# A change to a kernel

A Trainium2 kernel in raw Bass. Each change is traced through the code before it is run; then its result is given, and at the end why.

## The inputs

From the reference program:

~~~python
D_MODEL = 1024
BATCH = 1
SEQ = 256
DEPTH = 1
MIX_WIDTH = D_MODEL
CONV_CH = MIX_WIDTH // 2
RWKV_CH = MIX_WIDTH - CONV_CH
RWKV_HEAD = 64
RWKV_HEADS = RWKV_CH // RWKV_HEAD
CONV_WIDTH = 31
LORA_W = 64
LORA_A = 64
LORA_G = 128
RWKV_PROJ = 3 * RWKV_CH + LORA_W + LORA_A + LORA_G
IN_PROJ = 2 * CONV_CH + RWKV_PROJ
RWKV_SPLITS = [RWKV_CH, 2 * RWKV_CH, 3 * RWKV_CH, 3 * RWKV_CH + LORA_W, 3 * RWKV_CH + LORA_W + LORA_A]
PEER_HEADS = 8
PEER_NKEYS = 128
PEER_EXPERTS = PEER_NKEYS * PEER_NKEYS
PEER_DQ = 256
PEER_TOPK = 16
PEER_CHUNK = 128
RMS_EPS = 1e-6
LN_EPS = 1e-5
GN_EPS = 64e-5
F32 = jnp.float32
HEAD_DIM = 128
DSA_HEADS = 4
MOBA_HEADS = 4
IDX_HEADS = 8
IDX_DIM = 64
DSA_TOPK_MAX = 256
MOBA_BLOCK = 256
MOBA_TOPK = 3
D_FF = -(-8 * D_MODEL // 768) * 256
ROPE_THETA = 10000.0
EPS = 1e-6
NEG = -1e30
DSA_Q_BLOCK = 128
MOBA_Q_BLOCK = 32
DSA_W = DSA_HEADS * HEAD_DIM
MOBA_W = MOBA_HEADS * HEAD_DIM
IN_W = sum(IN_SIZES)
N_MOD = 6
def setup_inputs(seed=0):
    out = dict(first_inputs(seed))
    for name, value in second_inputs(seed + 1).items():
        if name != "x":
            out[name + "_2"] = value
    return out
def setup_inputs(seed=0):
    import zlib
    import numpy as np
    out = dict(_drawn_inputs(seed))
    spreads = {}
    factors = {'norm_mix_g': 4.509,
     'conv_dw_b': 5.268,
     'conv_ln_w': 6.759,
     'conv_ln_b': 6.914,
     'rwkv_w2': 2.905,
     'rwkv_a0': 4.147,
     'rwkv_k_k': 3.416,
     'rwkv_k_a': 3.591,
     'rwkv_gn_w': 7.424,
     'rwkv_gn_b': 7.369,
     'norm_ffn_g': 8.0,
     'g_mix_norm_2': 5.077,
     'g_ffn_norm_2': 4.07,
     'g_q_dsa_2': 8.0,
     'g_k_dsa_2': 8.0,
     'g_q_moba_2': 8.0,
     'g_k_moba_2': 8.0}
    for name, (base, spread) in spreads.items():
        noise = np.random.default_rng([zlib.crc32(name.encode()), seed]).standard_normal(out[name].shape)
        drawn = base * np.exp(spread * noise) if base else spread * noise
        out[name] = __import__('jax').numpy.asarray(drawn.astype(out[name].dtype))
    for name, factor in factors.items():
        out[name] = (out[name] * factor).astype(out[name].dtype)
    return out
~~~

## The kernel

This version passes the check below. Parts that the changes do not touch are left out, as marked.

~~~python
from contextlib import ExitStack
import numpy as np
import concourse.bass as bass
from concourse import mybir
ALU = mybir.AluOpType
ACT = mybir.ActivationFunctionType
F32 = mybir.dt.float32
U32 = mybir.dt.uint32
F32R = mybir.dt.float32r
AX_X = mybir.AxisListType.X
P = 128
D = 1024
KT = D // P
T = 256
TT = T // P
# ... lines 16 to 21 left out
HEADS, NKEYS, TOPK = 8, 128, 16
# ... lines 23 to 29 left out
RMS_EPS, LN_EPS, GN_EPS = 1e-6, 1e-5, 64e-5
# ... lines 31 to 61 left out
def shape_constants():
# ... lines 63 to 70 left out
    put("ones", 1.0)
# ... lines 72 to 98 left out
def build(nc, xT_in, vecs_in, consts_in, slots_in, experts_in, out):
    with ExitStack() as ctx:
        def sb(name, shape, dt=F32):
            return ctx.enter_context(nc.sbuf_tensor(name, shape, dt))
        def sem(name):
            return ctx.enter_context(nc.semaphore(name))
        psum = [ctx.enter_context(nc.psum_tensor(f"bank{i}", [P, 512], F32)) for i in range(8)]
        ring_at = -(-nc.sbuf_base // 32) * 32
        ring = sb("ring", [P, RING, SLOT])
        xT = sb("xT", [P, KT, T])
        uT = sb("uT", [P, KT, T])
        mixT = sb("mixT", [P, KT, T])
# ... lines 111 to 118 left out
        fgsq = sb("fgsq", [P, KT])
# ... lines 120 to 122 left out
        arena = sb("arena", [P, ARENA])
        ring_r = nc.alloc_sbuf_tensor_at("ring_r", [P, RING, SLOT], F32R, offset=ring_at)
        def area(at, *shape, rounded=False):
            n = int(np.prod(shape))
            assert at + n <= ARENA, (at, shape)
            a = arena[:, at:at + n]
            if rounded:
                a = nc.alloc_sbuf_tensor_at(f"rounded{at}", [P, n], F32R, offset=arena_at + 4 * at)[:, :]
            if len(shape) == 1:
                return a
            names = "abcde"[:len(shape)]
            kw = {k: s for k, s in zip(names[1:], shape[1:])}
            return a.rearrange(f"p ({' '.join(names)}) -> p {' '.join(names)}", **kw)
# ... lines 136 to 138 left out
        def vcol(name, j=0, n=1):
            return vec[:, VCOL[name] + j:VCOL[name] + j + n]
        ident, ones, bones = cst("ident"), cst("ones"), cst("bones")
        slot_loaded = [sem(f"slot_loaded{i}") for i in range(RING)]
        slot_used = [sem(f"slot_used{i}") for i in range(RING)]
# ... lines 144 to 155 left out
        def after(name, part=None):
# ... lines 157 to 167 left out
        seq_v, seq_a, seq_g = sem("seq_v"), sem("seq_a"), sem("seq_g")
# ... lines 169 to 178 left out
        gv_out, gv_col = sem("gv_out"), sem("gv_col")
        early_loaded, early_used = [sem(f"early_loaded{j}") for j in range(4)], sem("early_used")
        EARLY_AT = ARENA - GRING * 2 * D
# ... lines 182 to 220 left out
        def dve_mod(dve, g):
            dve.wait_ge(gv_col, g + 1)
            cols, bias = slice(16 * (g % 3), 16 * (g % 3) + 16), ("ada_b", "b_mod_2")[g // 3]
            return dve.tensor_tensor((mod1, mod2)[g // 3][:, cols], psum[MOD_BANK[g]][:, 0:16], vcol(bias, 16 * (g % 3), 16),
                                     ALU.add)
        nm_sq, nm_ms, nm_rstd, nm_n, nm_shift = (sem("nm_" + x) for x in ("sq", "ms", "rstd", "n", "shift"))
        shifted = [0]
        norms = [0]
        def inverse_root(act, dst, src, scale, eps, s, value):
            act.activation(dst, src, ACT.Ln, bias=eps, scale=scale).then_inc(s, 1)
            act.wait_ge(s, value)
            return act.activation(dst, dst, ACT.Exp, scale=-0.5)
        def act_squares(act, ready):
            for k in range(KT):
                ready(k)
                act.activation(uT[:, k, :], xT[:, k, :], ACT.Square).then_inc(nm_sq, 1)
        def pe_sum_squares(pe):
            for k in range(KT):
                pe.wait_ge(nm_sq, KT * norms[0] + k + 1)
                ins = pe.matmul(psum[0][:, 0:T], ones, uT[:, k, :], start=(k == 0), stop=(k == KT - 1))
            ins.then_inc(nm_ms, 1)
        class Norm:
            def __init__(self, gains, shifts, root=None):
                self.n, self.gains, self.shifts = norms[0], gains, shifts
                self.root = rstd[:] if root is None else root
                norms[0] += 1
            def act_rstd(self, act):
                act.wait_ge(nm_ms, self.n + 1)
                inverse_root(act, rstd[:], psum[0][:, 0:T], 1.0 / D, epsc[:, 0:1], nm_rstd,
                             2 * self.n + 1).then_inc(nm_rstd, 1)
            def act(self, act, split, rooted=False):
# ... lines 252 to 255 left out
                for k in range(KT + 2):
                    if k < KT:
                        act.wait_ge(nm_n, KT * self.n + k + 1)
                        act.activation(uT[:, k, :], uT[:, k, :], ACT.Identity,
# ... lines 260 to 266 left out
            def dve(self, dve, split):
                dve.wait_ge(nm_rstd, 2 * self.n + 2)
                for k in range(KT):
                    dve.scalar_tensor_tensor(uT[:, k, :], xT[:, k, :], self.gains[:, k:k + 1], self.root,
# ... lines 271 to 276 left out
        c_ready, c_zero, eps_ready = sem("c_ready"), sem("c_zero"), sem("eps_ready")
        vec_ready, con_ready, x_ready = sem("vec_ready"), sem("con_ready"), sem("x_ready")
        mix_norm = Norm(gain[:, 0, :], mod1[:, 0:8])
        norms[0] = 0
        with nc.Block() as block:
            @block.sync
            def _(sp):
# ... lines 284 to 286 left out
                sp.dma_start(xT[:], xT_in).then_inc(x_ready, 16)
                load_slots(sp, 1, after("ada"))
            @block.scalar
            def _(act):
                act.wait_ge(vec_ready, 16)
                act.wait_ge(c_zero, 1)
                act.activation(csil[:, 0, :, 0], vcol("c", 0, 8), ACT.Silu).then_inc(c_ready, 1)
                act.activation(csil[:, 1, :, 0], vcol("c_2", 0, 8), ACT.Silu).then_inc(c_ready, 1)
# ... lines 295 to 309 left out
            def _(dve):
                v = chain("v", dve, seq_v)
                dve.memset(csil[:], 0.0).then_inc(c_zero, 1)
                for j, e in enumerate((RMS_EPS, LN_EPS, GN_EPS, 1.0)):
# ... lines 314 to 316 left out
                v(dve.scalar_tensor_tensor(gain[:, 0, :], mod1[:, 8:16], 1.0, vcol("norm_mix_g", 0, 8), ALU.add, ALU.mult))
                dve.wait_ge(x_ready, 16)
                dve.wait_ge(con_ready, 16)
        norms[0] = 1
# ... lines 321 to 326 left out
        split_hi, split_lo, split_xhi, split_xlo = (sem("split_" + x) for x in ("hi", "lo", "xhi", "xlo"))
# ... lines 328 to 415 left out
        T2, T3, T4 = area(KEPT + 8192, CT, T), area(KEPT + 9216, CT, T), mixT[:, 4:8, :]
        def by_chunk(a):
            return a.rearrange("p c (n t) -> p c n t", n=NC)
        rw = {x: sem("rw_" + x) for x in ("xs", "th", "sg", "lora", "sigw", "a", "g", "L", "D", "sq", "ss", "nrm",
                                          "rk", "bonus", "gout", "ssmax")}
        in_mm, in_ev, in_zero, in_glu = sem("in_mm"), sem("in_ev"), sem("in_zero"), sem("in_glu")
        cv_loaded, cv_mm, cv_ev, cv_sum, cv_sub, cv_sq, cv_sd, cv_out = (
            sem(f"cv_{x}") for x in ("loaded", "mm", "ev", "sum", "sub", "sq", "sd", "out"))
# ... lines 424 to 426 left out
        win = Split([(WIN[i // 4], 512, (i % 4) * P, i) for i in range(NTILE)], KT, uT, KEPT, in_mm, buffers=4)
        with nc.Block() as block:
# ... lines 429 to 486 left out
            def _(act):
                mix_norm.act(act, win, rooted=True)
                for i in range(GLU_AT):
# ... lines 490 to 496 left out
                    else:
                        ins = act.activation(mixT[:, i - BIAS_AT, :], src, ACT.Sigmoid)
# ... lines 499 to 504 left out
                    elif i == 5:
                        for ct in range(CT):
                            act.wait_ge(rw["lora"], ct // 2 + 1)
                            half = slice((ct % 2) * T, (ct % 2 + 1) * T)
                            act.activation(T0[:, ct, :], psum[3 + ct // 2][:, half], ACT.Sigmoid,
                                           bias=vcol("rwkv_w0", ct)).then_inc(rw["sigw"], 1)
                            act.activation(T1[:, ct, :], psum[5 + ct // 2][:, half], ACT.Sigmoid,
                                           bias=vcol("rwkv_a0", ct)).then_inc(rw["a"], 1)
# ... lines 513 to 519 left out
                    elif i == 8:
                        act.wait_ge(in_zero, 4)
                        for sign in (-1, 1):
                            for ct in range(CT):
                                act.wait_ge(rw["L"], ct + 1)
                                if sign > 0:
                                    act.wait_ge(rw["D"], ct + 1)
                                act.activation(dec[:, ct, :, 1:] if sign < 0 else by_chunk(T3)[:, ct], by_chunk(T3)[:, ct],
                                               ACT.Exp, scale=sign * DECAY).then_inc(rw["D"], 1)
                    elif i == 10:
                        act.wait_ge(rw["ssmax"], 1)
                        act.activation(bv, bv, ACT.Ln).then_inc(rw["nrm"], 1)
                        act.wait_ge(rw["nrm"], 1)
                        act.activation(bv, bv, ACT.Exp, scale=-0.5).then_inc(rw["nrm"], 1)
                win.act_hi(act, NTILE - 1)
            @block.vector
            def _(dve):
                v = chain("v", dve, seq_v)
                r, k = xs[:, 0:4, :], xs[:, 4:8, :]
                def shift(first, last, evicted):
                    dve.wait_ge(in_ev, evicted)
                    v(dve.tensor_tensor(xs[:, first:last], pB[:, first:last, 0:T], pB[:, first:last, 1:T + 1], ALU.subtract))
                    for i in range(first, last):
                        ins = dve.scalar_tensor_tensor(xs[:, i, :], xs[:, i, :], vcol("rwkv_mu", i), pB[:, i, 1:T + 1],
                                                       ALU.mult, ALU.add)
# ... lines 545 to 556 left out
                for ct in range(CT):
                    dve.tensor_tensor_scan(T3[:, ct, :], cst("chunk"), T0[:, ct, :], 0.0, ALU.mult,
                                           ALU.add).then_inc(rw["L"], 1)
# ... lines 560 to 563 left out
                for ct in range(CT):
                    v(dve.tensor_scalar(T4[:, ct, :], k[:, ct, :], vcol("rwkv_k_k", ct), None, ALU.mult))
# ... lines 566 to 569 left out
                for ct in range(CT):
                    v(dve.tensor_scalar(T0[:, ct, :], T1[:, ct, :], -1.0, vcol("rwkv_k_a", ct), ALU.add, ALU.mult))
                v(dve.scalar_tensor_tensor(T0, T0, 1.0, k, ALU.add, ALU.mult))
# ... lines 573 to 582 left out
                for ct in range(CT):
                    v(dve.tensor_scalar(T2[:, ct, :], r[:, ct, :], vcol("rwkv_r_k", ct), None, ALU.mult))
# ... lines 585 to 590 left out
                dve.wait_ge(rw["D"], 2 * CT)
# ... lines 592 to 607 left out
                win.dve_lo(dve, 19)
                win.dve_lo(dve, 20)
                for ct in range(CT):
                    v(dve.scalar_tensor_tensor(bv[:, ct, :], bv[:, ct, :], vcol("rwkv_gn_b", ct), gate[:, ct, :],
# ... lines 612 to 619 stand in the diff
                    dve.wait_ge(in_mm, GLU_AT + i + 1)
                    if (GLU_AT + i) % 4 == 3 or i == CT - 1:
                        dve.sem_inc(slot_used[WIN[(GLU_AT + i) // 4] % RING], 1)
                    dve.tensor_tensor(ypad[:, i, TAPS - 1:TAPS - 1 + T], psum[(GLU_AT + i) % 3][:, 0:T], mixT[:, i, :],
# ... lines 624 to 627 left out
        flat_u, flat_m = (a[:, :, :].rearrange("p a t -> p (a t)") for a in (uT, mixT))
# ... lines 629 to 637 left out
        mean, var, squares = area(7182, T), area(7438, T), uT[:, 0:CT, :]
# ... lines 639 to 649 left out
        rc_mm, rc_ev, rc_copy, rc_y, rc_var, rc_sd = (sem(f"rc_{x}") for x in ("mm", "ev", "copy", "y", "var", "sd"))
# ... lines 651 to 679 left out
        with nc.Block() as block:
# ... lines 681 to 690 left out
            def _(pe):
# ... lines 692 to 703 left out
                def conv_sums(src):
                    for ct in range(CT):
                        ins = pe.matmul(psum[5][:, 0:T], ones, src(ct), start=(ct == 0), stop=(ct == CT - 1))
                    ins.then_inc(cv_sum, 1)
                for k, c in ORDER:
# ... lines 709 to 805 left out
                    elif (k, c) == ("RN", 2):
                        pe.wait_ge(cv_ev, CT)
                        conv_sums(lambda ct: mixT[:, ct, :])
# ... lines 809 to 835 left out
            def _(dve):
# ... lines 837 to 841 left out
                def statistics(c, part):
                    mu, vr = st[:, 0, c], st[:, 1, c]
                    wide = [P, CT, C]
                    if part == 0:
                        from_act(dve, "Y", c)
                        v(dve.tensor_reduce(mu, yn[:, c], AX_X, ALU.add))
# ... lines 848 to 852 left out
                    elif part == 3:
                        dve.tensor_reduce(vr, sq, AX_X, ALU.add).then_inc(rc_var, 1)
# ... lines 855 to 858 left out
                for k, c in ORDER:
# ... lines 860 to 874 left out
                    elif k in ("L1R", "L2R", "L3R"):
                        from_dve(dve, {"L1R": "R0", "L2R": "R1", "L3R": "R2"}[k], c)
                        ticked(dve.tensor_tensor(R[c], R[c], ps, ALU.add))
# ... lines 878 to 882 left out
                    else:
                        new, decay = Ss[(c + 1) % 2], dec[:, :, c, C:C + 1].to_broadcast([P, CT, C])
                        if c:
                            v(dve.tensor_tensor(new, Ss[c % 2], ps, ALU.add))
# ... lines 887 to 897 left out
                    elif k in ("RN", "H1", "H2", "H3") and c >= 2:
                        part = ("RN", "H1", "H2", "H3").index(k)
                        statistics(c - 1, part)
                        if (k, c) == ("H1", 2):
                            dve.wait_ge(cv_sum, 1)
                            v(dve.tensor_scalar(mean, psum[5][:, 0:T], 1.0 / CH, None, ALU.mult))
                            dve.tensor_tensor(mixT[:, 0:CT, :], mixT[:, 0:CT, :], mean.unsqueeze(1).to_broadcast([P, CT, T]),
# ... lines 905 to 916 left out
                for ct in range(CT):
                    dve.scalar_tensor_tensor(mixT[:, ct, :], mixT[:, ct, :], vcol("conv_ln_w", ct), var,
                                             ALU.mult, ALU.mult).then_inc(cv_out, 1)
                statistics(3, 4)
                for ct in range(CT):
                    dve.wait_ge(rc_mm, len(ORDER) + ct // 2 + 1)
                    v(dve.tensor_tensor(mixT[:, 4 + ct, :], psum[ct // 2][:, (ct % 2) * T:(ct % 2 + 1) * T], gate[:, ct, :],
                                        ALU.mult))
                    dve.tensor_tensor(mixT[:, 4 + ct, :], mixT[:, 4 + ct, :], bv[:, ct, :], ALU.add)
                v(dve_mod(dve, 2))
                v(dve.scalar_tensor_tensor(gain[:, 1, :], mod1[:, 32:40], 1.0, vcol("norm_ffn_g", 0, 8), ALU.add, ALU.mult))
            @block.scalar
            def _(act):
                def roots_of(c):
                    act.wait_ge(rc_var, c + 1)
                    act.activation(st[:, 2, c], st[:, 1, c], ACT.Ln, bias=epsc[:, 2:3], scale=1.0 / C).then_inc(rc_sd, 1)
                    act.wait_ge(rc_sd, 2 * c + 1)
                    act.activation(st[:, 2, c], st[:, 2, c], ACT.Exp, scale=-0.5).then_inc(rc_sd, 1)
                def conv_out(ct):
# ... lines 936 to 938 left out
                    act.activation(mixT[:, ct, :], psum[6 + ct % 2][:, 0:T], ACT.Identity,
                                   bias=vcol("conv_dw_b", ct)).then_inc(cv_ev, 1)
                act.preload_act_table_set("natural_log_exp_and_others")
                for k, c in ORDER:
# ... lines 943 to 959 left out
                    elif (k, c) == ("V1", 2):
                        act.wait_ge(cv_sub, 1)
                        act.activation(squares, mixT[:, 0:CT, :], ACT.Square).then_inc(cv_sq, 1)
# ... lines 963 to 973 left out
                for ct in range(CT):
                    act.activation(mixT[:, ct, :], mixT[:, ct, :], ACT.Silu, bias=vcol("conv_ln_b", ct))
        if STOP == "rwkv":
            return
        def residual_split(tag, name, tiles, kts, rhs, at, width=512, **how):
            s0 = SLOTS[name][0]
            return Split([(s0 + s, width, col, i) for i, (s, col) in enumerate(tiles)], kts, rhs, at, sem(tag + "_mm"),
                         **how)
        def residual_block(tag, name, tiles, rhs, gates, load, at, width=512, kts=KT, buffers=6, x_split=None,
                           squares=True, early_rows=False, split=None, following=None):
            ev = sem(tag + "_ev")
# ... lines 985 to 987 left out
            with nc.Block() as block:
# ... lines 989 to 1001 left out
                def _(act):
# ... lines 1003 to 1010 left out
                    for i in range(len(tiles)):
# ... lines 1012 to 1015 left out
                        if squares:
                            act.wait_ge(ev, i + 1)
                            act.activation(uT[:, i, :], xT[:, i, :], ACT.Square).then_inc(nm_sq, 1)
                @block.vector
                def _(dve):
# ... lines 1021 to 1026 left out
                    for i, (s, _) in enumerate(tiles):
# ... lines 1028 to 1032 left out
                        dve.scalar_tensor_tensor(xT[:, i, :], psum[i][:, 0:T], gates[:, i:i + 1], xT[:, i, :],
                                                 ALU.mult, ALU.add).then_inc(ev, 1)
# ... lines 1035 to 1037 left out
        residual_block("o1", "w_out", eight, mixT, mod1[:, 16:24], (after("ada_b"), after("w_out")), 0, early_rows=True)
# ... lines 1039 to 1041 left out
        NHP = 2 * HEADS
        NROW = TT * NSEL
        DIAGS = 4
        utok = area(0, TT, D)
        prob = area(10240, TT, NSEL)
        expert = area(10496, TT, NSEL).bitcast(U32)
        hdot = area(10752, NROW)
        hgel = area(11008, NROW)
        diag = area(11264, DIAGS, P)
        ROWS_AT = ARENA - GRING * 2 * D
# ... lines 1052 to 1058 stand in the diff
        def temp(at, *shape):
            n = int(np.prod(shape))
            names = "abcd"[:len(shape)]
            return temps[:, at:at + n].rearrange(f"p ({' '.join(names)}) -> p {' '.join(names)}",
# ... lines 1063 to 1071 left out
        wq_mm, wq_ev, ut_mm, ut_ev = sem("wq_mm"), sem("wq_ev"), sem("ut_mm"), sem("ut_ev")
        keys_loaded, mod2_read = sem("keys_loaded"), sem("mod2_read")
        sc_mm, sc_used, tk_ready, tk_best, tk_exp, tk_expert = (
            sem(x) for x in ("sc_mm", "sc_used", "tk_ready", "tk_best", "tk_exp", "tk_expert"))
        row_loaded = [sem(f"row_loaded{j}") for j in range(GRING)]
        rows_used, dotted, gelued, diag_ready = (sem(x) for x in ("rows_used", "dotted", "gelued", "diag_ready"))
        px_ev, px_mm, px_out, px_sq, px_gsq, px_ms, px_var = (sem("px_" + x) for x in ("ev", "mm", "out", "sq", "gsq",
                                                                                       "ms", "var"))
        wq = Split([(SLOTS["w_q"][0] + i // 4, 512, (i % 4) * P, i) for i in range(NHP)], KT, uT, 2048, wq_mm,
                   buffers=4)
        def q_tile(i):
            return slot(SLOTS["w_q"][0] + i // 4)[:, 0:TT, (i % 4) * P:(i % 4 + 1) * P]
        def row_of(h, tt, k):
            return (h * TT + tt) * TOPK + k
        def picked(a, h):
# ... lines 1087 to 1092 stand in the diff
            def _(sp):
                sp.dma_start(mixT[:, :, :].rearrange("p a t -> p (a t)"), slots_in[KEYS_AT][:, 0:NHP * NKEYS]
                             ).then_inc(keys_loaded, 16)
                load_slots(sp, after("w_out"), SLOTS["w_in2"][0])
# ... lines 1097 to 1100 left out
            def _(pool):
                pool.wait_ge(early_used, 4)
                for h in range(HEADS):
# ... lines 1104 to 1114 left out
            def _(pe):
# ... lines 1116 to 1131 left out
                def out_flips(tt):
                    pe.wait_ge(px_ev, 2 * tt + 2)
                    for b in range(4):
                        for k in (2 * b, 2 * b + 1):
# ... lines 1136 to 1150 stand in the diff
                    for tt in range(TT):
                        ins = pe.transpose(psum[2 * tt + k // 4][:, (k % 4) * P:(k % 4 + 1) * P],
                                           uT[:, k, half_tile(tt)], ident)
                    if k % 4 == 3:
# ... lines 1155 to 1165 left out
                for h in range(HEADS):
                    for tt in range(TT):
                        for k in range(TOPK):
                            r, n = row_of(h, tt, k), tt * TOPK + k
                            if h < HEADS - 2:
                                if n == 4:
                                    piece(2 * h + 4)
                                if n == 12:
# ... lines 1174 to 1183 stand in the diff
                                                rows[:, r % GRING, D + 512 * half:D + 512 * half + 512],
# ... lines 1185 to 1191 stand in the diff
                def best_exp(h):
                    act.wait_ge(tk_best, h + 1)
                    act.activation(picked(prob, h), picked(prob, h), ACT.Exp).then_inc(tk_exp, 1)
                def q_out(i):
                    act.wait_ge(wq_mm, i + 1)
                    act.copy(q_tile(i), psum[4 + i % 2][:, 0:T].rearrange("p (a b) -> p a b", a=TT)).then_inc(wq_ev, 1)
                def squares(tt):
                    for k in range(KT):
# ... lines 1200 to 1205 stand in the diff
                q_out(1)
                for n in range(2 * TT):
                    act.wait_ge(ut_mm, n // 2 + 1)
                    act.copy(utok[:, n % 2, 512 * (n // 2):512 * (n // 2) + 512],
# ... lines 1210 to 1216 left out
                for h in range(HEADS):
                    for tt in range(TT):
                        for k in range(TOPK):
                            r, n = row_of(h, tt, k), tt * TOPK + k
                            if h < HEADS - 2:
                                if n == 7:
                                    q_out(2 * h + 4)
                                    wq.act_hi(act, 2 * h + 6)
                                if n == 15:
                                    q_out(2 * h + 5)
# ... lines 1227 to 1237 stand in the diff
                act.preload_act_table_set("natural_log_exp_and_others")
                act.wait_ge(rows_used, NROW)
# ... lines 1240 to 1249 stand in the diff
                count = [0]
                bc = [P, TT, TOPK, TOPK]
                def top_step(s, src, wrk, vals, inds, n):
# ... lines 1253 to 1274 left out
                def candidates():
# ... lines 1276 to 1278 left out
                    v(dve.tensor_tensor(cand.rearrange("p t (a b) -> p t a b", a=TOPK),
                                        top[:, :, 0, :].unsqueeze(3).to_broadcast(bc),
                                        top[:, :, 1, :].unsqueeze(2).to_broadcast(bc), ALU.add))
# ... lines 1282 to 1288 left out
                def decode(half, part):
# ... lines 1290 to 1295 left out
                    else:
                        v(dve.tensor_tensor(hot, hot, topi[:, :, half, :].unsqueeze(2).to_broadcast(bc), ALU.mult))
                        v(dve.tensor_reduce(pick[:, half], hot, AX_X, ALU.add))
                def experts(h):
                    v(dve.scalar_tensor_tensor(pick[:, 0], pick[:, 0], float(NKEYS), pick[:, 1], ALU.mult, ALU.add))
                    dve.tensor_copy(picked(expert, h), pick[:, 0]).then_inc(tk_expert, 1)
                def gates(h):
                    dve.wait_ge(tk_exp, h + 1)
                    v(dve.tensor_reduce(den[:, :, 0], picked(prob, h), AX_X, ALU.add))
# ... lines 1305 to 1313 left out
                def add_out(tt):
                    for k in range(KT):
                        dve.wait_ge(px_mm, 4 * tt + k // 2 + 1)
                        dve.scalar_tensor_tensor(xT[:, k, half_tile(tt)],
                                                 psum[4 + k // 2][:, (k % 2) * T + tt * P:(k % 2) * T + (tt + 1) * P],
# ... lines 1319 to 1328 stand in the diff
                    key_step(0, s)
                candidates()
                for s in range(5):
                    cand_step(s)
# ... lines 1333 to 1342 left out
                v(dve.scalar_tensor_tensor(gain[:, 2, :], mod2[:, 8:16], 1.0, vcol("g_mix_norm_2", 0, 8), ALU.add, ALU.mult))
                v(dve.tensor_tensor(gain[:, 2, :], gain[:, 2, :], vcol("final_g", 0, 8), ALU.mult))
                before = None
                for h in range(HEADS):
                    for tt in range(TT):
                        for k in range(TOPK):
                            r, n = row_of(h, tt, k), tt * TOPK + k
                            dve.wait_ge(row_loaded[r % GRING], 16 * (r // GRING + 1))
                            dve.tensor_tensor_reduce(rows[:, r % GRING, 0:D], rows[:, r % GRING, 0:D], utok[:, tt, :],
                                                     1.0, 0.0, ALU.mult, ALU.add, hdot[:, r:r + 1]).then_inc(dotted, 1)
                            if before:
# ... lines 1354 to 1362 stand in the diff
                                key_step(h + 1, n - 1)
                            if n == 6:
                                candidates()
                            if 7 <= n <= 11:
# ... lines 1367 to 1373 left out
                            if n == 18:
                                wq.dve_lo(dve, 2 * h + 6)
                            if n == 22:
                                wq.dve_lo(dve, 2 * h + 7)
# ... lines 1378 to 1392 stand in the diff
        qk = area(0, 16, T)
        qki = area(4096, 5, T)
        vtok = area(5376, 2, TT, CH)
        sgate = area(7424, 2 * KT, T)
        wi = area(11520, TT, HEADS)
        IDX_SCALE = (8 ** -0.5) * (64 ** -0.5)
        full = slice(0, P)
        def item(kind, s, col, dst, func=ACT.Copy, scale=1.0):
            return kind, s, col, dst, func, scale
# ... lines 1402 to 1406 left out
        items += [item("weight", 4, tt, wi[:, tt, :], scale=IDX_SCALE) for tt in range(TT)]
# ... lines 1408 to 1411 left out
        i2_mm, i2_ev = sem("i2_mm"), sem("i2_ev")
        i2_feat = [n for n, it in enumerate(items) if it[0] == "feat"]
        wi2 = Split([(SLOTS["w_in2"][0] + items[n][1], 512, items[n][2], n) for n in i2_feat], KT, uT, 11552, i2_mm)
        whi = area(21792, KT, CH, rounded=True)
        rope, rope_loaded = area(25900, 1792), sem("rope_loaded")
        tok_hi, tok_lo = sem("tok_hi"), sem("tok_lo")
# ... lines 1418 to 1427 left out
        with nc.Block() as block:
# ... lines 1429 to 1433 left out
            def _(pe):
                s0 = SLOTS["w_in2"][0]
                for n, (kind, s, col, *_) in enumerate(items):
# ... lines 1437 to 1445 left out
                    for k in range(KT):
                        if kind == "weight":
                            ins = pe.matmul(bank[:, 0:HEADS], uT[:, k, cols], w[:, k, P:P + HEADS],
# ... lines 1449 to 1458 left out
            def _(act):
                s0 = SLOTS["w_in2"][0]
                mix2_norm.act(act, wi2, rooted=True)
                for n, (kind, s, col, dst, func, scale) in enumerate(items):
# ... lines 1463 to 1467 left out
                    width = {"feat": T, "token": CH, "weight": HEADS}[kind]
                    act.activation(dst, psum[n % 8][:, 0:width], func, scale=scale).then_inc(i2_ev, 1)
# ... lines 1470 to 1474 left out
            def _(dve):
                mix2_norm.dve(dve, wi2)
                for k in range(KT):
                    dve.scalar_tensor_tensor(xT[:, k, :], xT[:, k, :], vcol("final_g", k), roots[:, 0, :],
# ... lines 1479 to 1493 left out
        hr = {x: sem("hr_" + x) for x in ("sq", "mm", "iev", "sev", "rec", "nrm", "cs", "rev", "fin")}
        gains2 = ("g_q_dsa_2", "g_k_dsa_2", "g_q_moba_2", "g_k_moba_2")
        gt_mm, gt_ev = sem("gt_mm"), sem("gt_ev")
        def pe_gate(pe, n):
# ... lines 1498 to 1501 left out
            for k in range(KT):
                ins = pe.matmul(psum[4 + n % 3][:, 0:T], slot(at)[:, k, (n % 4) * P:(n % 4 + 1) * P],
                                uT[:, k, :], start=(k == 0), stop=(k == KT - 1))
# ... lines 1505 to 1511 left out
        with nc.Block() as block:
# ... lines 1513 to 1516 left out
            def _(pe):
                pe.wait_ge(rope_loaded, 16)
                for g in range(GROUPS):
# ... lines 1520 to 1530 left out
                    for j in range(2):
# ... lines 1532 to 1535 left out
                        elif g < 11:
                            l, r = ones, rs[:, 2 * (g - 3) + j, :]
# ... lines 1538 to 1546 left out
            def _(act):
                for i in range(4):
                    act.activation(rs[:, 4 * i:4 * i + 4, :], qk[:, 4 * i:4 * i + 4, :], ACT.Square).then_inc(hr["sq"], 1)
                act.preload_act_table_set("natural_log_exp_and_others")
                for g in range(3, 11):
                    act.wait_ge(hr["mm"], g + 1)
                    act.activation(rs[:, 2 * g - 6:2 * g - 4, :], psum[g % 4][:, :].rearrange("p (j t) -> p j t", j=2),
                                   ACT.Ln, bias=epsc[:, 0:1], scale=1.0 / HD).then_inc(hr["sev"], 1)
                for i in range(8):
                    act.wait_ge(hr["sev"], i + 1)
                    act.activation(rs[:, 2 * i:2 * i + 2, :], rs[:, 2 * i:2 * i + 2, :], ACT.Exp,
                                   scale=-0.5).then_inc(hr["rec"], 1)
# ... lines 1559 to 1561 left out
            def _(dve):
                dve.wait_ge(rope_loaded, 16)
                v = chain("v", dve, seq_v)
                def rotate(g, x, n, which, base):
# ... lines 1566 to 1572 left out
                    dve.tensor_tensor(x, x, t, ALU.add).then_inc(hr["fin"], 1)
# ... lines 1574 to 1576 left out
                for i in range(8):
                    dve.wait_ge(hr["rec"], i + 1)
                    for j in (2 * i, 2 * i + 1):
                        dve.scalar_tensor_tensor(qk[:, j, :], qk[:, j, :], vcol(gains2[j // 4]), rs[:, j, :],
# ... lines 1581 to 1590 left out
        ix_mm, ix_relu, ix_acc, ix_top = sem("ix_mm"), sem("ix_relu"), sem("ix_acc"), sem("ix_top")
        width = [P * (tt + 1) for tt in range(TT)]
        with nc.Block() as block:
# ... lines 1594 to 1597 left out
            def _(pe):
                for n in range(TT * HEADS):
                    tt, h = n // HEADS, n % HEADS
# ... lines 1601 to 1609 left out
            def _(act):
                for n in range(TT * HEADS):
                    tt = n // HEADS
# ... lines 1613 to 1619 left out
            def _(dve):
                for n in range(TT * HEADS):
                    tt, h = n // HEADS, n % HEADS
# ... lines 1623 to 1627 left out
                    dve.scalar_tensor_tensor(dst, relu[:, n % 4, 0:width[tt]], wi[:, tt, h:h + 1], prev,
                                             ALU.mult, ALU.add).then_inc(ix_acc, 1)
                dve.wait_ge(ix_acc, TT * HEADS)
# ... lines 1631 to 1647 left out
                for tt in range(TT):
                    w = slice(0, width[tt])
                    v(dve.tensor_scalar(maskd[:, tt, w], left[:, tt, w], TAKEN / 2, NEG, ALU.is_gt, ALU.mult))
                    v(dve.tensor_tensor(maskd[:, tt, w], maskd[:, tt, w], causal[:, tt, w], ALU.add))
# ... lines 1652 to 1655 left out
        br_mm, br_ev, br_t = sem("br_mm"), sem("br_ev"), sem("br_t")
        wbr = Split([(SLOTS["w_br"][0] + n // 8, D, (n % 8) * P, n) for n in range(16)], 4, mixT, 19840, br_mm)
# ... lines 1658 to 1661 left out
        at = {x: sem("at_" + x) for x in ("s", "sm", "max", "exp", "rec", "p", "t", "pT", "o", "oT")}
# ... lines 1663 to 1665 left out
        with nc.Block() as block:
# ... lines 1667 to 1707 left out
            def _(dve):
                for n in range(NI + 1):
                    if n < NI:
# ... lines 1711 to 1715 left out
                        dve.scalar_tensor_tensor(sm[:, n % 4, 0:w], psum[n % 3][:, 0:w], HD ** -0.5, mask,
                                                 ALU.mult, ALU.add).then_inc(at["sm"], 1)
# ... lines 1718 to 1730 left out
                v(dve.scalar_tensor_tensor(gain[:, 3, :], mod2[:, 32:40], 1.0, vcol("g_ffn_norm_2", 0, 8), ALU.add, ALU.mult))
            @block.scalar
            def _(act):
                for n in range(NI + 3):
                    if n < NI:
                        b, h, tt, w = what(n)
                        act.wait_ge(at["max"], n + 1)
                        act.activation(sm[:, n % 4, 0:w], sm[:, n % 4, 0:w], ACT.Exp, bias=nmax[:, n:n + 1],
# ... lines 1739 to 1745 left out
                    if n >= 3:
                        b, h, tt, w = what(n - 3)
                        act.wait_ge(at["o"], n - 2)
                        act.copy(mixT[:, 4 * b + h, tt * P:(tt + 1) * P], psum[6 + (n - 3) % 2][:, 0:P]).then_inc(at["oT"], 1)
# ... lines 1750 to 1755 left out
        o2 = residual_split("o2", "w_out2", eight, KT, merged, 0, buffers=5, x_at=11552,
                            own=(sem("o2_hi"), sem("o2_lo")))
        with nc.Block() as block:
# ... lines 1759 to 1778 left out
            def _(dve):
                s0 = SLOTS["w_br"][0]
                wbr.dve_x(dve)
                for n in range(16):
# ... lines 1783 to 1793 left out
                    if b:
                        dve.wait_ge(br_ev, n + 1)
                        dve.tensor_tensor(merged[:, m, :], merged[:, m, :], dst, ALU.add).then_inc(br_t, 1)
# ... lines 1797 to 1803 left out
        gu_mm, gu_act, gu_ev = sem("gu_mm"), sem("gu_act"), sem("gu_ev")
        NGU = SLOTS["w_gu"][1]
        wgu = Split([(SLOTS["w_gu"][0] + n // 4, 512, (n % 4) * P, n) for n in range(4 * NGU)], KT, uT, 5632, gu_mm,
# ... lines 1807 to 1809 left out
        ff_hi = sem("ff_hi")
# ... lines 1811 to 1871 left out
        out_done = sem("out_done")
        with nc.Block() as block:
            @block.sync
            def _(sp):
                sp.dma_start(out, xT[:]).then_inc(out_done, 16)
                sp.wait_ge(out_done, 16)
STOP = None
def kernel(**inputs):
# ... lines 1880 to 1905 left out
    wi = np.concatenate([wi[:, i * P:(i + 1) * P] for i in order] + [np.zeros((D, 2 * P), np.float32)], axis=1)
# ... lines 1907 to 1923 left out
    tiles(s + 4, np.concatenate([wi[:, 2048:2112], wi[:, 2048:2120],
                                        np.zeros((D, 376), np.float32)], axis=1))
# ... lines 1926 to 1940 left out
    xT = np.ascontiguousarray(w["x"][0].T.reshape(KT, P, T).transpose(1, 0, 2))
    nc = bacc.Bacc("TRN2", target_bir_lowering=False, num_devices=1)
    arrays = {"xT_in": xT, "vecs_in": vecs, "consts_in": consts, "slots_in": slots, "experts_in": experts}
# ... lines 1944 to 1949 left out
    return np.ascontiguousarray(o.transpose(1, 0, 2).reshape(D, T).T).reshape(1, T, D)
~~~

## The check

Each version is built for the chip and then run in the instruction-level simulator with its race detector on. The run must end, and the outputs must be finite and agree with the reference within bounds. A version can fail by a data race, a semaphore race, a deadlock, NaN or inf, wrong values, a read of memory that it has not written, or a refusal by the build. The simulator fills memory that was never written with NaN and refuses most reads of bytes that still belong to an earlier tile.

## Change 1, to the kernel above

~~~diff
--- before.py
+++ after.py
@@ -612,8 +612,9 @@
                                                ALU.add, ALU.mult))
                 for ct in range(CT):
                     v(dve.tensor_scalar(gate[:, ct, :], gate[:, ct, :], vcol("rwkv_gn_w", ct), None, ALU.mult))
-                v(dve.tensor_scalar(fgsq[:, :], vcol("final_g", 0, 8), 1.0 / D, None, ALU.mult))
-                v(dve.tensor_tensor(fgsq[:, :], fgsq[:, :], vcol("final_g", 0, 8), ALU.mult))
+                v(dve.tensor_scalar(fgsq[:, 0:4], vcol("final_g", 0, 4), 1.0 / D, None, ALU.mult))
+                v(dve.tensor_tensor(fgsq[:, 0:4], fgsq[:, 0:4], vcol("final_g", 0, 4), ALU.mult))
+                v(dve.tensor_scalar(fgsq[:, 4:8], vcol("final_g", 4, 4), D ** -0.5, None, ALU.mult))
                 win.dve_lo(dve, 21)
                 dve.wait_ge(in_ev, GLU_AT)
                 for i in range(CT):
@@ -1052,7 +1053,7 @@
         rows = area(ROWS_AT, GRING, 2 * D)
         assert ROWS_AT >= 11264 + DIAGS * P
         ptok = area(0, TT, D)
-        roots = area(27692, 2, T)
+        roots = mixT[:, 0:2, :]
         gsq = area(2048, KT, T)
         keys = mixT[:, :, :].rearrange("p a (b k) -> p (a b) k", k=NKEYS)
         temps = uT[:, :, :].rearrange("p a t -> p (a t)")
@@ -1087,6 +1088,8 @@
             return a[:, :, h * TOPK:(h + 1) * TOPK]
         def half_tile(tt):
             return slice(tt * P, tt * P + P)
+        px_gsqa, px_ln = sem("px_gsqa"), sem("px_ln")
+        GSQ_DVE = 4
         TILE0_DONE = row_of(HEADS - 1, 0, TOPK - 1) + 1
         with nc.Block() as block:
             @block.sync
@@ -1136,15 +1139,19 @@
                             ins = pe.transpose(psum[4 + b][:, (k % 2) * T + tt * P:(k % 2) * T + (tt + 1) * P],
                                                ptok[:, tt, k * P:(k + 1) * P], ident)
                         ins.then_inc(px_mm, 1)
-                def out_sums(tt):
-                    for k in range(KT):
-                        pe.wait_ge(px_sq, KT * tt + k + 1)
-                        pe.matmul(psum[0][:, half_tile(tt)], ones, uT[:, k, half_tile(tt)],
-                                  start=(k == 0), stop=(k == KT - 1))
-                        pe.wait_ge(px_gsq, KT * tt + k + 1)
-                        ins = pe.matmul(psum[1][:, half_tile(tt)], ones, gsq[:, k, half_tile(tt)],
-                                        start=(k == 0), stop=(k == KT - 1))
-                    ins.then_inc(px_ms, 1)
+                def out_sum(tt, k):
+                    pe.wait_ge(px_sq, KT * tt + k + 1)
+                    pe.matmul(psum[0][:, half_tile(tt)], ones, uT[:, k, half_tile(tt)],
+                              start=(k == 0), stop=(k == KT - 1))
+                def out_gsum(tt, k):
+                    if k < GSQ_DVE:
+                        pe.wait_ge(px_gsq, GSQ_DVE * tt + k + 1)
+                    else:
+                        pe.wait_ge(px_gsqa, (KT - GSQ_DVE) * tt + k - GSQ_DVE + 1)
+                    ins = pe.matmul(psum[1][:, half_tile(tt)], ones, gsq[:, k, half_tile(tt)],
+                                    start=(k == 0), stop=(k == KT - 1))
+                    if k == KT - 1:
+                        ins.then_inc(px_ms, 1)
                 pe_mod(pe, 3, 0, 4)
                 for k in range(KT):
                     pe.wait_ge(nm_shift, shifted[0] + k + 1)
@@ -1174,10 +1181,11 @@
                                     piece(2 * h + 5)
                                 if n == 20:
                                     scores(h + 2)
-                            if h == HEADS - 1 and n == 24:
+                            if h == HEADS - 1 and n == 20:
                                 out_flips(0)
-                            if h == HEADS - 1 and n == 31:
-                                out_sums(0)
+                            if h == HEADS - 1 and 23 <= n < 31:
+                                out_sum(0, n - 23)
+                                out_gsum(0, n - 23)
                             pe.wait_ge(diag_ready, r + 1)
                             for half in range(2):
                                 ins = pe.matmul(psum[2 * tt + half][:, :], diag[:, r % DIAGS, :],
@@ -1185,7 +1193,10 @@
                                                 start=(h == 0 and k == 0), stop=(h == HEADS - 1 and k == TOPK - 1))
                             ins.then_inc(rows_used, 1)
                 out_flips(1)
-                out_sums(1)
+                for k in range(KT):
+                    out_sum(1, k)
+                for k in range(KT):
+                    out_gsum(1, k)
                 pe.sem_inc(nm_ms, 1)
             @block.scalar
             def _(act):
@@ -1200,6 +1211,9 @@
                         act.wait_ge(px_out, KT * tt + k + 1)
                         act.activation(uT[:, k, half_tile(tt)], xT[:, k, half_tile(tt)], ACT.Square,
                                        scale=D ** -0.5).then_inc(px_sq, 1)
+                    for k in range(GSQ_DVE, KT):
+                        act.activation(gsq[:, k, half_tile(tt)], xT[:, k, half_tile(tt)], ACT.Square,
+                                       scale=fgsq[:, k:k + 1]).then_inc(px_gsqa, 1)
                 ffn_norm.act(act, wq)
                 wq.act_hi(act, 3)
                 q_out(0)
@@ -1227,11 +1241,11 @@
                                     wq.act_hi(act, 2 * h + 7)
                             if h < HEADS - 1 and n == 20:
                                 best_exp(h + 1)
-                            if h == HEADS - 1 and n == 20:
+                            if h == HEADS - 1 and n == 18:
                                 act.wait_ge(rows_used, TILE0_DONE)
                                 for half in range(2):
                                     act.copy(ptok[:, 0, 512 * half:512 * half + 512], psum[half][:, :]).then_inc(px_ev, 1)
-                            if h == HEADS - 1 and n == 30:
+                            if h == HEADS - 1 and n == 22:
                                 squares(0)
                             act.wait_ge(dotted, r + 1)
                             act.activation(hgel[:, r:r + 1], hdot[:, r:r + 1], ACT.Gelu).then_inc(gelued, 1)
@@ -1240,10 +1254,12 @@
                 act.copy(ptok[:, 1, 0:512], psum[2][:, :]).then_inc(px_ev, 1)
                 squares(1)
                 act.sem_inc(nm_sq, KT)
-                act.wait_ge(px_var, 2)
-                act.activation(roots[:, :, :], roots[:, :, :], ACT.Ln).then_inc(nm_rstd, 1)
-                act.wait_ge(nm_rstd, 2 * norms[0] + 1)
-                act.activation(roots[:, :, :], roots[:, :, :], ACT.Exp, scale=-0.5).then_inc(nm_rstd, 1)
+                for tt in range(TT):
+                    act.wait_ge(px_var, 2 * tt + 2)
+                    act.activation(roots[:, :, half_tile(tt)], roots[:, :, half_tile(tt)], ACT.Ln).then_inc(px_ln, 1)
+                    act.wait_ge(px_ln, tt + 1)
+                    ins = act.activation(roots[:, :, half_tile(tt)], roots[:, :, half_tile(tt)], ACT.Exp, scale=-0.5)
+                ins.then_inc(nm_rstd, 2)
             @block.vector
             def _(dve):
                 v = chain("v", dve, seq_v)
@@ -1319,10 +1335,17 @@
                                                  mod1[:, 40 + k:41 + k], xT[:, k, half_tile(tt)],
                                                  ALU.mult, ALU.add).then_inc(px_out, 1)
                 def gain_squares(tt):
-                    for k in range(KT):
+                    for k in range(GSQ_DVE):
                         dve.wait_ge(px_out, KT * tt + k + 1)
                         dve.scalar_tensor_tensor(gsq[:, k, half_tile(tt)], xT[:, k, half_tile(tt)], fgsq[:, k:k + 1],
                                                  xT[:, k, half_tile(tt)], ALU.mult, ALU.mult).then_inc(px_gsq, 1)
+                def variances(tt):
+                    dve.wait_ge(px_ms, tt + 1)
+                    dve.tensor_scalar(roots[:, 0, half_tile(tt)], psum[0][:, half_tile(tt)], RMS_EPS, None,
+                                      ALU.add).then_inc(px_var, 1)
+                    dve.wait_ge(px_var, 2 * tt + 1)
+                    dve.scalar_tensor_tensor(roots[:, 1, half_tile(tt)], roots[:, 0, half_tile(tt)], RMS_EPS,
+                                             psum[1][:, half_tile(tt)], ALU.mult, ALU.add).then_inc(px_var, 1)
                 ffn_norm.dve(dve, wq)
                 wq.dve_lo(dve, 3)
                 for s in range(5):
@@ -1354,9 +1377,9 @@
                                 make_diag(*before)
                             before = (h, tt, k)
                             if h == HEADS - 1:
-                                if n == 26:
+                                if n == 21:
                                     add_out(0)
-                                if n == 28:
+                                if n == 22:
                                     gain_squares(0)
                                 continue
                             if 1 <= n <= 5:
@@ -1378,15 +1401,12 @@
                             if n == 24:
                                 gates(h + 1)
                 make_diag(*before)
+                variances(0)
                 dve.wait_ge(rows_used, NROW)
                 dve.tensor_copy(ptok[:, 1, 512:1024], psum[3][:, :]).then_inc(px_ev, 1)
                 add_out(1)
                 gain_squares(1)
-                dve.wait_ge(px_ms, 2)
-                dve.tensor_scalar(roots[:, 0, :], psum[0][:, 0:T], RMS_EPS, None, ALU.add).then_inc(px_var, 1)
-                dve.wait_ge(px_var, 1)
-                dve.scalar_tensor_tensor(roots[:, 1, :], roots[:, 0, :], RMS_EPS, psum[1][:, 0:T],
-                                         ALU.mult, ALU.add).then_inc(px_var, 1)
+                variances(1)
         if STOP == "peer":
             return
         mix2_norm = Norm(gain[:, 2, :], mod2[:, 0:8], roots[:, 1, :])
~~~

### Trace

1. The diff, hunk by hunk.
 - `fgsq`: columns 0:4 hold g²/D as before. Columns 4:8 hold g·D^-0.5.
 - `roots` moves from arena 27692 to `mixT[:, 0:2, :]`, which are bytes of `keys`.
 - New semaphores are `px_gsqa` and `px_ln`, and `GSQ_DVE = 4`.
 - PE: `out_sums` splits into `out_sum` (psum[0]) and `out_gsum` (psum[1]). For tile 0, flips run at n=20 and sums at n=23..30.
 - ACT: `squares` also writes gsq k=4..7. The ptok copy moves to n=18 and squares to n=22. The roots are taken per half, then `nm_rstd` is raised by 2.
 - DVE: `gain_squares` covers k=0..3. `add_out(0)` runs at n=21 and `gain_squares(0)` at n=22. `variances(tt)` replaces the final pair, and `variances(0)` precedes the rows_used wait.

2. Values of fgsq. ACT computes func(scale·x), so `ACT.Square` with `scale=fgsq[:, k:k+1]` gives (x·g/√D)² = x²g²/D. The DVE form gives x·(g²/D)·x, which is the same quantity. `vcol("final_g", 4, 4)` is columns 4..7 and lands in fgsq 4..7. The writes sit in an earlier Block on the `v` chain. A [128,1] SBUF scale is legal for ACTIVATE. Every printed use of fgsq is covered: DVE k<4, ACT k≥4.

3. ptok copy at n=18. `ptok` and `utok` are both area(0, TT, D). Does the ACT write of ptok[:,0] hit utok[:,0] while dots still read it? TILE0_DONE = row_of(7,0,15)+1 = 239+1 = 240. Row 239's PE matmul waits diag_ready 240, and its diag depends on dot 239, the last dot that reads utok[:,0]. Later dots read utok[:,1], at 1024..2047. psum[0] and psum[1] get their last row matmul at r=239; PE then writes psum[2] and psum[3]. Can ACT block itself? Diag 239 is built in DVE's n=16 trip and needs gelu 239, already issued by ACT. The copy is reached at r=242, so there is no cycle.

4. Flips at n=20. `pe.wait_ge(px_ev, 2)` is met by ACT's two copies at n=18. PE reaches n=20 after matmul n=19, whose diag comes in DVE trip n=20. The flips write psum[4..7]. The last printed `piece` and `scores` calls are at h=5, and their results went through later DVE and ACT steps. DVE trip n=21 does dot 21, diag 20 (needs gelu 20), then `add_out(0)` waiting px_mm 1..4. PE issues those before waiting for diag 20. No loop appears.

5. Squares at n=22. ACT waits px_out 1..8, raised in DVE trip 21. DVE trip 22 runs dot 22, diag 21 (gelu 21 was issued before squares), then `gain_squares(0)`, raising px_gsq to 4. DVE trip 23 needs gelu 22, which ACT issues after its twelve squares; these wait only on px_out. The four gsq activations carry no wait, but the preceding k=7 trip waited px_out 8, after every tile-0 xT write.

6. PE n=23..30. At n=23 `out_sum(0,0)` waits px_sq 1 and `out_gsum(0,0)` waits px_gsq 1. At n=27, k=4, gsqa must be 4·0+4-4+1 = 1; at n=30, k=7, it must be 4. PE at n=23 has finished matmul n=22, hence diag 22, built in DVE trip 23 after gelu 22, so every needed count has been issued. Row loads cannot close a cycle here: the DVE trips these sums need are already past. DIAGS=4 slots are likewise not held by a pending sum.

7. Banks. Row matmuls keep groups open in psum[2] and psum[3] while the sums accumulate in psum[0] and psum[1]. The Trainium skill's PSUM page says a first matmul clears written-bits over its own bank, so separate banks do not disturb each other. ACT's reads of psum[0..1] precede its px_sq increments, on a FIFO engine, so PE overwrites after them.

8. Tile 1 starts a new group at psum[0][:, 128:256]. Does it collide with DVE's read of tile 0's half? `variances(0)` is issued before `add_out(1)`. `out_sum(1,0)` waits px_sq 9, which needs ACT after px_out 9, which comes from DVE after `variances(0)`. The bits cleared for tile 0 do not matter, as its sum was finished by k=7 and data is not cleared. `out_flips(1)` needs px_ev 4, including DVE's copy, which stands after `add_out(0)`, so banks 4..7 are free.

9. End of tile 1. All eight sums precede all eight gsums; px_gsq waits run 5..8 and gsqa waits 5..8. The increments total 8 and 8. `ins.then_inc(px_ms, 1)` fires at k=7 of each tile. MATMULs complete in order, so psum[0] is complete as well. `variances(1)` waits 2.

10. `px_var` runs 1,2 for tile 0 and 3,4 for tile 1; DVE waits 1 and 3, ACT waits 2 and 4. Both increments come from DVE. `variances(0)` waits px_ms 1, raised at PE n=30, before PE needs diag 31; the final diag was issued earlier anyway. Formula: roots0 = mean+eps, roots1 = roots0·eps + gsum, unchanged. Ln(0) touches columns 0:128 of both rows while DVE may write 128:256: disjoint bytes. Exp waits px_ln 1 and then 2, covering same-engine read-after-write.

11. `roots` in mixT. `keys` is read by PE `scores(h+2)`, last at h=5, for head 7. DVE's first roots write waits px_ms from PE in head 7, so those reads are over. The old place could not serve: 27692 lies above ROWS_AT's region of live row buffers, whereas mixT is idle by then. In the next Block the printed destinations qk, qki, vtok, sgate, wi, wi2 (11552), whi (21792) and rope are arena areas, not mixT. Lines 1402 to 1427 and 1479 to 1493 are partly omitted, so an unseen mixT write there is undecidable.

12. Reuse of gsq (arena 2048..4095) and uT six or more trips earlier. wq's weight pieces end at h=5, and ACT's write follows px_out, itself after PE flips. uT temps serve the top-k, and the printed h=7 trips `continue` before any such step. make_diag's body is omitted, but the earlier code already squared into uT with diags outstanding, with DVE then PE order the same. The ACT write also follows DVE's trip 21, so top-k reads are ordered.

13. `nm_rstd`. The old total was 1+1; the new one is a single increment of 2 on the second Exp. Exp(0) precedes it on strict FIFO ACT, and a Block end follows. Is 2 allowed? The Trainium skill's overview lists compute semaphores as incrementing by 1. The passing kernel's `act.sem_inc(nm_sq, KT)` is a sequencer operation, so it does not settle an engine-attached 2. This remains a small build risk.

14. Two extra semaphores stay under the 256 on the core, of which some are reserved, as far as the printed names go; the full count needs omitted lines.

15. Weighing: counts, banks and in-order chains close. The riskiest new access is the early roots write over keys in mixT, closed by `dve.wait_ge(px_ms, tt + 1)`. Residual risk lies in the increment of 2 and in omitted users of mixT. The forecast is a pass.

Verdict before the run: it passes the check (chance of passing: 86 in 100).

### Result

The version passed the check. It also gave the right result on a Trainium2 chip.

## Why change 1 passed

A near version failed with a data race:

~~~text
RaceCondition: Single-core race (core 0)
READ(arena) without proper synchronization with prior op WRITE(arena) which is DVE instruction #1430, but this READ is only synchronized with DVE instructions through #1429.
Prior Instruction I-8556 : DVE TensorScalarPtr wait:S[px_ms]>=1 out=[dt.float32@arena_set+27692:[[28292, 128], [1, 128]]] in=[dt.float32@bank0_set:[[512, 128], [1, 128]], 0.000001] op0=AluOpType.add reverse0=False op1=AluOpType.bypass reverse1=False apply_transpose=False is_tensor_scalar_addr=False is_scalar_tensor_tensor=False is_tensor_tensor_scan=False negate_second_output=False  update:S[px_var]++1
[cut]
~~~

From that version to this one:

~~~diff
--- before.py
+++ after.py
@@ -1054,5 +1054,5 @@
         assert ROWS_AT >= 11264 + DIAGS * P
         ptok = area(0, TT, D)
-        roots = area(27692, 2, T)
+        roots = mixT[:, 0:2, :]
         gsq = area(2048, KT, T)
         keys = mixT[:, :, :].rearrange("p a (b k) -> p (a b) k", k=NKEYS)
~~~

The risk is that `variances(0)` now writes `roots` before `dve.wait_ge(rows_used, NROW)`, so those bytes must already be free. `roots = mixT[:, 0:2, :]` makes them so. They alias `keys`, and the last printed key read is `scores(h + 2)` at h=5. The first `roots` write waits `px_ms`, which PE raises in head 7 at n=30, after those matmuls in program order.

The near version kept `area(27692, 2, T)`. Its message prints an arena pitch of 28292, and `ROWS_AT = ARENA - GRING * 2 * D`, so `rows` fills the arena up to 28292. The last slot starts at 28292 - 2048 = 26244. The flagged write covers 27692..27819, words 1448..1575 of that slot, inside the expert half that PE reads at `D + 512 * half`.

`px_ms` at 1 says that tile 0's sums are done, not that the last rows have been read. The message orders the READ only through DVE #1429 and the write is #1430. Likely the READ is a late row matmul whose newest DVE wait is the final `diag_ready`; the message as cut does not name it. The old code wrote `roots` only after the `rows_used` wait, which protected the place.

The message reports only that the READ is not ordered against the write. The rule behind it is that, within one Block, a write needs a wait covering every other engine's reads of the old contents of the same bytes.

The trace in hindsight. Step 11 decided it: it placed the last key read at h=5 and the first `roots` write behind `px_ms`, and it saw that live row buffers rule out the old address. One phrase there is false: "27692 lies above ROWS_AT's region". The arena pitch is 28292, so 27692..28203 lies inside `rows`, in its last slot.

The run settles step 13's doubt: an engine-attached `then_inc(nm_rstd, 2)` builds and works, also on the chip. It also settles step 14's semaphore count, and step 11's doubt about unseen `mixT` users as far as the checked run reaches. Step 12 leaned on the omitted `make_diag` and on what the earlier code did.

To carry over. When a write moves ahead of a wait such as `rows_used`, list every buffer overlaying its destination and check that the remaining wait (`px_ms` here) covers their last reads and writes; otherwise keep the old wait, add one that covers them, or move the destination to bytes already free.
